# A change to a kernel

A Trainium2 kernel in raw Bass. Each change is traced through the code before it is run; then its result is given, and at the end why.

## The inputs

From the reference program:

~~~python
D_MODEL = 1024
BATCH = 1
SEQ = 512
DEPTH = 2
EPS = 1e-6
DA_HEADS = 8
DA_QK_DIM = 64
DA_V_DIM = 2 * DA_QK_DIM
DA_WIDTH = DA_HEADS * DA_V_DIM
Q_BLOCK = 128
ML_HEADS = 4
ML_QK_DIM = 128
ML_V_DIM = 256
ML_WIDTH = ML_HEADS * ML_V_DIM
ML_CHUNK = 128
CONV_WIDTH = 4
SG_GROUPS = 8
SG_CHUNK = 128
SG_WIDTH = 2 * D_MODEL
SG_GROUP_DIM = SG_WIDTH // SG_GROUPS
EVEN_SIZES = (
    DA_HEADS * 2 * DA_QK_DIM,
    DA_HEADS * 2 * DA_QK_DIM,
    DA_WIDTH,
    DA_WIDTH,
    2 * ML_HEADS * ML_QK_DIM,
    ML_WIDTH,
    ML_HEADS,
    ML_HEADS,
    ML_WIDTH,
    ML_WIDTH,
)
EVEN_IN = sum(EVEN_SIZES)
ODD_SIZES = (SG_WIDTH, SG_WIDTH, SG_WIDTH)
ODD_IN = sum(ODD_SIZES)
DEPTH_2 = 1
N_META = 16
CONV_WIDTH_2 = 3
D_CONV = D_MODEL
CONV_GROUPS = 16
SB_HEAD_DIM = 64
SB_HEADS = 16
D_ATTN = SB_HEADS * SB_HEAD_DIM
N_BRANCH = 2
D_IN = 3 * D_CONV + 3 * D_ATTN + N_BRANCH * D_MODEL
D_FF = 2816
RMS_EPS = 1e-6
_drawn_inputs = setup_inputs
def setup_inputs(seed=0):
    out = dict(first_inputs(seed))
    for name, value in second_inputs(seed + 1).items():
        if name != "x":
            out[name + "_2"] = value
    return out
def setup_inputs(seed=0):
    import zlib
    import numpy as np
    out = dict(_drawn_inputs(seed))
    spreads = {}
    factors = {'l0_b_igate': 64.0,
     'l0_conv_b': 3.16,
     'l0_lambda_q2': 5.565,
     'l0_lambda_k2': 27.493,
     'b_gate_2': 8.0,
     'l0_lambda_q1': 64.0,
     'l0_lambda_k1': 64.0}
    for name, (base, spread) in spreads.items():
        noise = np.random.default_rng([zlib.crc32(name.encode()), seed]).standard_normal(out[name].shape)
        drawn = base * np.exp(spread * noise) if base else spread * noise
        out[name] = __import__('jax').numpy.asarray(drawn.astype(out[name].dtype))
    for name, factor in factors.items():
        out[name] = (out[name] * factor).astype(out[name].dtype)
    return out
~~~

## The kernel

This version passes the check below. Parts that the changes do not touch are left out, as marked.

~~~python
import math
from contextlib import ExitStack
import concourse.bass as bass
from concourse import mybir
ALU = mybir.AluOpType
ACT = mybir.ActivationFunctionType
F32 = mybir.dt.float32
F32R = mybir.dt.float32r
BF16 = mybir.dt.bfloat16
AX_X = mybir.AxisListType.X
P = 128
EPS = 1e-6
# ... lines 13 to 24 left out
class Chain:
# ... lines 26 to 34 left out
    def done(self, rounds):
# ... lines 36 to 43 left out
):
    _, T, D = x.shape
    KD = D // P
    NT = T // P
    NM = meta_tokens_2.shape[0]
    TF = NM + T
    MA = 4
    A0 = NM - MA
    TA = TF - A0
    QD = l0_lambda_q1.shape[0]
# ... lines 54 to 59 left out
    NP = KD
# ... lines 61 to 88 left out
    for r, rows in enumerate(ROWS):
        at = 0
        for name, src in rows:
# ... lines 92 to 95 left out
    with ExitStack() as ctx:
        def sem(name):
            return ctx.enter_context(nc.semaphore(name))
        def sems(stage, names):
            return {n: sem(f"{stage}_{n}") for n in names.split()}
# ... lines 101 to 105 left out
        def sb(reg, name, shape, dt=F32):
            n = 2 if dt == BF16 else 4
            for s in shape[1:]:
                n *= s
            t = nc.alloc_sbuf_tensor_at(name, shape, dt, offset=reg[1])
            reg[1] += (n + 31) // 32 * 32
            assert reg[1] <= reg[2] + 31, (name, reg)
            return t
# ... lines 114 to 124 left out
        half = sb(const, "half", [P, 8])
# ... lines 126 to 166 left out
        B = region(2 * KD * TA * 4)
# ... lines 168 to 211 left out
        w_ = again(W)
# ... lines 213 to 216 left out
        vtok = sb(w_, "vtok", [P, 2, NT, P])
        tz = sb(w_, "tz", [P, T])
        zs = sb(w_, "zs", [P, 2, T])
        pr = sb(w_, "pr", [P, 2, T])
# ... lines 221 to 224 left out
        kl = [sb(r, f"kl{i}", [P, 2, T], F32R) for i, r in enumerate((a_, w_))]
        ysb = sb(again(W, 224352 - 187488), "ysb", [P, T])
        w_ = again(W)
# ... lines 228 to 245 left out
        w_ = again(W, 218272 - 187488)
# ... lines 247 to 254 left out
        m_to0 = sb(again(B, (KD + 4) * T * 4), "m_to0", [P, NT, 2 * P])
        gv = sb(again(A), "gv", [P, 2 * KD, NT, P])
        s_lo = sb(again(A), "s_lo", [P, 2 * KD, T], F32R)
        s_hi = sb(again(B), "s_hi", [P, 2 * KD, T], F32R)
        b_ = again(B)
        wsp = sb(b_, "wsp", [P, SG, P])
        w_ = again(W)
# ... lines 262 to 268 left out
        vb = sb(w_, "vb", [P, T])
        yb = sb(w_, "yb", [P, T])
        assert w_[1] <= W[0] + AT_W
        AB = [A[0], A[0], B[2]]
        gates = sb(AB, "gates", [P, 2, KD, TA])
        at_yc = AB[1]
        yc = sb(AB, "yc", [P, KD, TA])
# ... lines 276 to 281 stand in the diff
        c_lo = sb(X_, "c_lo", [P, KD, TA], F32R)
        AB = [A[0], A[0], B[2]]
# ... lines 284 to 291 stand in the diff
        s_vt = sb(w_, "s_vt", [P, 2, NT, P])
        s_vmp = sb(w_, "s_vmp", [P, 2, P])
        s_qm = sb(w_, "s_qm", [P, NP, MA])
        s_km = sb(w_, "s_km", [P, NP, NM])
        s_mT = sb(w_, "s_mT", [2 * NM, NP * MA])
        assert w_[1] <= W[0] + AT_W
        w_ = again(W, AT_W)
        s_vm = sb(w_, "s_vm", [2 * NM, NP, P])
        cb = sb(w_, "cb", [P, TA])
        s_e = sb(w_, "s_e", [P, 2, TF])
# ... lines 302 to 307 left out
        yf = sb([A[0], A[0], B[2]], "yf", [P, KF, T])
        w_ = again(W)
        f_u = sb(w_, "f_u", [P, 2, TA])
# ... lines 311 to 321 left out
        def bank(name, n=1):
            return ctx.enter_context(nc.psum_tensor(name, [P, n, 512], F32))
        pj = bank("pj", 2)
        zz = bank("zz", 2)
        tr = bank("tr", 2)
        tt, rb = tr[:, 0:1, :], tr[:, 1:2, :]
        oa = bank("oa", 2)
        oo, aux = oa[:, 0:1, :], oa[:, 1:2, :]
        rows_of = {0: (zz, oa, tr, zz), 1: (zz, pj, oa, tr), 2: (oa, zz, pj, tr), 3: (zz, oa, pj, tr), 4: (oa, tr, pj, zz)}
        FIRST_BANKS = [(oa[:, 0, :], pj[:, 0, :]), (oa[:, 1, :], pj[:, 1, :]), (zz[:, 0, :], oa[:, 0, :]),
                       (zz[:, 1, :], zz[:, 0, :])]
        FIRST_UP = [(oa[:, 0, :], pj[:, 0, :]), (oa[:, 1, :], pj[:, 1, :])]
# ... lines 334 to 340 left out
        S = sems("setup", "rows_in first_in meta_in zeros consts ones turned copied lam_step meta_step blank")
        N = sems("norm", "done summed power1 gained residual squared power2 scaled turned rounded split eps")
        gains_in = [sem(f"gains_in{q}") for q in range(5)]
        G = sems("gates", "copied moved_f step")
        DA = sems("diff", "qhi khi qk v vturned vtok tanh zs scores nmax exp probs turned probsT pv square o mean power "
                          "scaled oturned y yhi ylo")
        ML = sems("mlstm", "conv_in conv silu_t qk half vtok kturned ktok rows spread dmask products weights update state "
# ... lines 348 to 354 stand in the diff
        META_STEP = {name: i + 1 for i, name in enumerate(
            "even scores logs weights probs turned probsT values out".split())}
        HL = sems("halo", "step")
        SETUP_META = {name: i + 1 for i, name in enumerate("square power scaled turned rounded split".split())}
        HALO_STEP = {name: i + 1 for i, name in enumerate(
            "part kept whole added turned square1 sum1 mean1 power1 square2 sum2 mean2 power2 split".split())}
        FF = sems("ffn", "half u conv gelu y yhi ylo last last_sum last_gain")
# ... lines 362 to 367 left out
        HALF = [slice(0, TA // 2), slice(TA // 2, TA)]
        FULL = [slice(0, TF // 2), slice(TF // 2, TF)]
        HN, FN = TA // 2, TF // 2
# ... lines 371 to 445 left out
        def _(pool):
# ... lines 447 to 464 left out
            pool.affine_select(out=own_head[:, QD:P], in_=own_head[:, QD:P], compare_op=ALU.is_ge, fill=0.0, base=-NM,
                               pattern=[[0, QD]], channel_multiplier=1).then_inc(S["consts"], 1)
# ... lines 467 to 472 left out
            def power(mean, done, n):
                pool.wait_ge(mean, n)
                pool.tensor_tensor(rstd[:, 0:NT], ms[:, 0:NT], half[:, 0:NT], ALU.pow).then_inc(done, 1)
            eps = Chain(pool, N["eps"])
            def row_power(ready, n, dst, src, done):
                pool.wait_ge(ready, n)
                rows, width = src.shape
                eps(pool.tensor_scalar(src, src, EPS, None, ALU.add))
                pool.tensor_tensor(dst, src, half[0:rows, 0:width], ALU.pow).then_inc(done, 1)
# ... lines 482 to 536 left out
        def _(act):
# ... lines 538 to 548 left out
            def sum_row(q, t):
# ... lines 550 to 555 left out
                act.activation(scaled[q][:, t % 2, :], rows_of[q][t][:].rearrange("p b n -> p (b n)"), ACT.Square,
                               scale=D ** -0.5, accum_out=n_ms[:, t:t + 1]).then_inc(N["summed"], 1)
# ... lines 558 to 674 left out
            def taken(b):
# ... lines 676 to 685 left out
                else:
                    act.activation(m_to0[:, (b - 4) * 2:(b - 3) * 2, :], src.rearrange("p (t n) -> p t n", t=2), ACT.Tanh,
                                   scale=0.5).then_inc(ML["tanh_o"], 1)
# ... lines 689 to 719 left out
            def ml_tail(hd):
                for v in range(2):
                    act.wait_ge(ML["y"], hd * 2 + (v + 1))
                    act.activation(y_hi[:, bass.ds(hd * 2 + (KD + v), 1), :], m_y[:, v:v + 1, :],
                                   ACT.Copy).then_inc(ML["yhi"], 1)
# ... lines 725 to 731 left out
            def ml_tanh_z(hd, v):
                finished(M_0 + 6 + v, hd, 8)
                act.activation(m_tr[:], pj[:, (M_0 + 6 + v) % 2, :], ACT.Tanh, scale=0.5).then_inc(ML["tanh_z"], 1)
            def ml_head(hd):
# ... lines 736 to 744 left out
                act.activation(m_cvin[:, 0, KW - 1:KW - 1 + T], bk(0), ACT.Copy).then_inc(ML["conv_in"], 1)
# ... lines 746 to 748 left out
                act.activation(m_cvin[:, 1, KW - 1:KW - 1 + T], bk(1), ACT.Copy).then_inc(ML["conv_in"], 1)
                act.wait_ge(ML["conv"], hd * 2 + 1)
                act.activation(m_tcv[:, 0, :], m_cvo[:, 0, :], ACT.Tanh, scale=0.5).then_inc(ML["silu_t"], 1)
                begin(2)
                act.wait_ge(ML["conv"], hd * 2 + 2)
                act.activation(m_tcv[:, 1, :], m_cvo[:, 1, :], ACT.Tanh, scale=0.5).then_inc(ML["silu_t"], 1)
                act.wait_ge(ML["half"], hd * 2 + 1)
                act.activation(m_v[:, 0:2, 0:2 * P], by_token(2), ACT.Copy).then_inc(ML["vtok"], 1)
                finished(M_0 + 3, hd, 8)
                act.activation(m_v[:, 2:NT, 0:2 * P], by_token(3), ACT.Copy).then_inc(ML["vtok"], 1)
# ... lines 759 to 767 left out
                act.wait_ge(ML["half"], hd * 2 + 2)
                act.activation(m_to[:, 0:2, :], by_token(4), ACT.Tanh, scale=0.5).then_inc(ML["tanh_o"], 1)
                finished(M_0 + 5, hd, 8)
                act.activation(m_to[:, 2:NT, :], by_token(5), ACT.Tanh, scale=0.5).then_inc(ML["tanh_o"], 1)
# ... lines 772 to 814 left out
            def v_half(p):
                for t in range(NT):
                    if t < NT - 1:
                        act.wait_ge(SV["half"], (NT - 1) * p + t + 1)
# ... lines 819 to 832 left out
            def round_y(f):
                act.wait_ge(SU["y"], f + 1)
                act.activation(s_hi[:, bass.ds(f, 1), :], yb[:].unsqueeze(1), ACT.Copy).then_inc(SU["yhi"], 1)
            def uz(f, i, c, prev=True):
# ... lines 837 to 840 left out
                act.activation(ub[:], pj[:, (U_0 + c) % 2, :], ACT.Gelu_apprx_tanh).then_inc(SU["gelu"], 1)
                split(U_0 + c + 1 + AHEAD, i, 4)
                finished(U_0 + c + 1, i, 4)
                act.activation(zt[:], pj[:, (U_0 + c + 1) % 2, :], ACT.Tanh, scale=0.5).then_inc(SU["tanh"], 1)
# ... lines 845 to 869 left out
            def logs(pr, d, table=True):
                n, j = (d + 1) * P, pr * NT + d
# ... lines 872 to 880 left out
                link(act.activation(s_e[:, :, 0:NM + n], s_e[:, :, 0:NM + n], ACT.Exp, scale=-1.0))
                act.activation(s_e[:, :, 0:NM + n], s_e[:, :, 0:NM + n], ACT.Ln, bias=1.0).then_inc(MX["log"], 1)
            def weights(pr, d):
                n, j = (d + 1) * P, pr * NT + d
                act.wait_ge(MX["w"], j + 1)
                need(act, MX["turned"], j)
                act.activation(s_am[:], s_e[:, :, 0:NM], ACT.Exp)
                act.activation(s_a[:, :, 0:n], s_e[:, :, NM:NM + n], ACT.Exp).then_inc(MX["a"], 1)
            def take(t, p, par, hf, first, src=None):
                src = pj[:, hf, :] if src is None else src
# ... lines 891 to 899 stand in the diff
                        need(act, MX["conv"], p)
                        act.activation(s_v[:, 0:NM], src[:, 0:NM], ACT.Copy)
                    at = slice(NM + hf * FN, NM + (hf + 1) * FN)
                    ins, done = act.activation(s_v[:, at], src[:, 0:FN], ACT.Copy), "v"
                elif t == 3:
                    if hf == 0:
                        need(act, MX["conv"], p)
                    ins, done = act.activation(cb[:, HALF[hf]], src[:, 0:HN], ACT.Copy), "b"
                elif t == 4:
                    if hf == 0:
                        act.wait_ge(MX["vturned"], p + 1)
                    ins, done = act.activation(cx[:, KW2 - 1 + hf * HN:KW2 - 1 + (hf + 1) * HN], pj[:, hf, 0:HN],
                                               ACT.Copy), "c"
                else:
                    g = t - 6
                    ins = act.activation(gates[:, g, bass.ds(p, 1), HALF[hf]], pj[:, hf:hf + 1, 0:HN], ACT.Tanh,
                                         scale=0.5, bias=hbg[:, bass.ds(p + g * KD, 1)])
                    done = "g"
                ins.then_inc(MX[done], 1)
            def round_o(k):
                act.wait_ge(MX["yclo"], KD)
                act.wait_ge(MX["meta_step"], META_STEP["out"])
                act.wait_ge(MX["o"], k + 1)
                act.activation(a_hi[:, k, :], oT[:, k, :], ACT.Copy).then_inc(MX["ahi"], 1)
            def first_four():
                for t in range(NSLOT):
                    act.wait_ge(MX["half"], t + 1)
# ... lines 927 to 932 left out
            def pair(p, par, prev=True, prev2=True, first=False):
                for t in range(8):
# ... lines 935 to 941 left out
                    if t < 5:
                        act.wait_ge(MX["half"], p * 8 + (t + 1))
# ... lines 944 to 948 left out
                    if t > 5:
                        act.wait_ge(MX["half"], p * 8 + (t + 1))
# ... lines 951 to 962 left out
            for k in range(KD):
                act.wait_ge(MX["conv"], NP)
                act.activation(c_hi[:, k, :], yc[:, k, :], ACT.Copy).then_inc(MX["ychi"], 1)
            def branch(t):
                split(C_0 + t + AHEAD)
            def meta_logs():
                act.preload_act_table_set("natural_log_exp_and_others")
                act.wait_ge(MX["meta_step"], META_STEP["scores"])
                act.wait_ge(MX["probsT"], (NP - 1) * NT - 1)
# ... lines 972 to 983 left out
            act.wait_ge(MX["meta_step"], META_STEP["weights"])
# ... lines 985 to 1004 left out
            for f in range(KD):
# ... lines 1006 to 1011 left out
                act.activation(m_hi[:, f, :], gates[:, 1, f, :], ACT.Copy).then_inc(MX["mhi"], 1)
# ... lines 1013 to 1031 left out
            def first_ups():
                for f in range(2):
                    act.wait_ge(FF["half"], f + 1)
                    act.activation(f_u[:, f, HALF[0]], FIRST_UP[f][0][:, 0:HN], ACT.Copy).then_inc(FF["u"], 1)
                for f in range(2):
                    finished(F_0 + 2 * f)
                    act.activation(f_u[:, f, HALF[1]], FIRST_UP[f][1][:, 0:HN], ACT.Copy).then_inc(FF["u"], 1)
                    split(F_0 + 2 * f + NSLOT)
                    act.wait_ge(FF["conv"], f + 1)
# ... lines 1041 to 1043 left out
            def up(f, i, c):
                par = c // 2
                split(F_0 + c + AHEAD, i, 4)
                act.wait_ge(FF["conv"], f - 1)
                for hf in range(2):
                    if hf == 0:
                        act.wait_ge(FF["half"], f + 1)
                    else:
                        finished(F_0 + c, i, 4)
                    act.activation(f_u[:, par, HALF[hf]], pj[:, hf, 0:HN], ACT.Copy).then_inc(FF["u"], 1)
                split(F_0 + c + 1 + AHEAD, i, 4)
                act.wait_ge(FF["conv"], f + 1)
# ... lines 1056 to 1081 left out
            for nh in range(2):
# ... lines 1083 to 1085 left out
                act.activation(scaled[4][:, (NT - 1) % 2, nh * 512:(nh + 1) * 512], rows_of[4][NT - 1][:, nh, :], ACT.Square,
                               scale=D ** -0.5,
                               accum_out=n_ms[:, NT - 1 + nh * NT:NT + nh * NT]).then_inc(FF["last_sum"], 1)
        @block.tensor
        def _(pe):
# ... lines 1091 to 1129 left out
            def part(n, dst, hi, lo, tok, done=None, start=True):
                slot, _ = weight_slot(n, 0, 0)
                pe.wait_ge(lo_done, n + NSLOT + 1)
                for k in range(KD):
                    pe.matmul(dst, w_hi[:, slot, k, :], hi[:, k, tok], start=(start and k == 0), stop=False,
                              skip_group_check=True)
                    pe.matmul(dst, w_hi[:, slot, k, :], lo[:, k, tok], start=False, stop=False,
                              skip_group_check=True)
                    ins = pe.matmul(dst, w_lo[:, slot, k, :], hi[:, k, tok], start=False, stop=(k == KD - 1),
                                    skip_group_check=True)
# ... lines 1140 to 1234 left out
            def scores(hd, qt, par):
# ... lines 1236 to 1240 left out
                for c in range(2):
                    pe.matmul(zz[:, c, 0:n], q[:, c, new], k[:, c, 0:n], start=True, stop=False, skip_group_check=True)
                    pe.matmul(zz[:, c, 0:n], q[:, c, new], lo[:, c, 0:n], start=False, stop=False,
                              skip_group_check=True)
                for c in range(2):
                    ins = pe.matmul(zz[:, c, qt * P:n], ident_b[:], mask_le[:], start=False, stop=True,
                                    skip_group_check=True)
# ... lines 1248 to 1371 left out
            for c in range(NT):
                ins = pe.matmul(zz[:, 0, c * P:(c + 1) * P], ident_b[:], mask_ge[:], start=False, stop=(c == NT - 1),
                                skip_group_check=True)
# ... lines 1375 to 1405 left out
            for c, dst in enumerate((zz, tt, oo)):
                if c == 1:
                    pe.wait_ge(ML["weights"], 2)
# ... lines 1409 to 1412 left out
            pe.wait_ge(DA["vtok"], HD)
# ... lines 1414 to 1424 left out
            def ml_head(hd):
# ... lines 1426 to 1437 left out
                pe.wait_ge(ML["rows"], hd + 1)
                pe.matmul(tt[:, 0, :], m_sel[:], r_iw[:], start=True, stop=True).then_inc(ML["spread"], 1)
                pe.matmul(zz[:, 0, :], m_sel[:], r_nm[:], start=True, stop=True)
                for c in range(NT):
                    ins = pe.matmul(zz[:, 0, c * P:(c + 1) * P], ident_b[:], mask_ge[:], start=False, stop=(c == NT - 1),
                                    skip_group_check=True)
                ins.then_inc(ML["spread"], 1)
                pe.wait_ge(ML["qk"], hd * 2 + 2)
# ... lines 1446 to 1453 left out
                pe.wait_ge(ML["vtok"], hd * 2 + 1)
                tokens(4, hd, 8, 0)
                pe.wait_ge(ML["vtok"], hd * 2 + 2)
                pe.wait_ge(ML["weights"], hd * 2 + 2)
# ... lines 1458 to 1483 left out
                turns(tile0 + k0, pairs, hi, lo, [at(k0 + j) for j in range(NSLOT)], tok0, stop=True, done=N["done"],
                      ready=lambda j: ready(k0 + j), after=after, last_halves=last_halves)
# ... lines 1486 to 1508 left out
            ins.then_inc(SV["turned"], 1)
# ... lines 1510 to 1536 left out
            def halves(n, it, per, half_done, hi, lo, at, width, free, ready=None, middle=None):
                if ready:
# ... lines 1539 to 1541 left out
                    abreast(ready, [(n, pj[:, hf, 0:width], hi, lo, toks[hf], tile_done if hf else half_done)
# ... lines 1543 to 1546 left out
                for hf in range(2):
# ... lines 1548 to 1551 left out
                    dst = pj[:, hf, 0:width]
                    for k in range(KD):
                        pe.matmul(dst, w_hi[:, slot, k, :], hi[:, k, tok], start=(k == 0), stop=False)
                        pe.matmul(dst, w_hi[:, slot, k, :], lo[:, k, tok], start=False, stop=False)
                        ins = pe.matmul(dst, w_lo[:, slot, k, :], hi[:, k, tok], start=False, stop=(k == KD - 1))
                    ins.then_inc(tile_done if hf else half_done, 1)
            def pair_scores(pr, d, par):
                q0, n = MA + d * P, (d + 1) * P
                last = d == NT - 1
# ... lines 1561 to 1576 stand in the diff
                ins.then_inc(MX["z"], 1)
            def turn_pair(pr, d):
                j = pr * NT + d
                pe.wait_ge(MX["a"], j + 1)
                need(pe, MX["probsT"], j)
                pe.transpose(aux[0:2 * NM, 0, 512 - P:512], s_am[:].rearrange("p c n -> p (c n)"), ident[:])
# ... lines 1583 to 1585 left out
                ins.then_inc(MX["turned"], 1)
            def pair_values(pr, d, par):
                j, at = pr * NT + d, slice(d * P, (d + 1) * P)
                pe.wait_ge(MX["probsT"], j + 1)
                if d == 0:
                    pe.wait_ge(MX["vtok"], pr + 1)
                    need(pe, MX["o"], pr)
                pe.matmul(oo[:, 0, at], s_vmp[:, par, :], s_aTm[:], start=True, stop=False, skip_group_check=True)
                for k in range(d + 1):
                    for c in range(2):
                        r = slice(c * QD, (c + 1) * QD)
                        ins = pe.matmul(oo[r, 0, at], s_vt[:, par, k, r], s_aT[:, c, k, :], start=False, stop=(k == d),
                                        skip_group_check=True)
                ins.then_inc(MX["pv"], 1)
            def first_four(turn_v):
                pe.wait_ge(*x_ready(2, 1))
                for hf in range(2):
                    if hf:
# ... lines 1604 to 1610 stand in the diff
                        if hf and t == 3:
                            turn_v()
                        if hf == 0 and t == 2:
                            turn_row(2, 2)
                            turn_row(2, 3)
            def pair(p, par, prev=True, prev2=True, first=False):
# ... lines 1617 to 1630 stand in the diff
                            pe.wait_ge(MX["probsT"], p * NT - 3)
                        pe.transpose(rb[0:2 * NM, 0, 0:P], s_v[:, 0:2 * NM], ident[:])
                        for k in range(NT):
                            ins = pe.transpose(aux[:, 0, k * P:(k + 1) * P],
                                               s_v[:, 2 * NM + k * P:2 * NM + (k + 1) * P], ident[:])
                        ins.then_inc(MX["vturned"], 1)
                    if first and t < NSLOT:
                        if t == 0:
                            first_four(turn_v)
                    else:
                        at, width = (0, FN) if t in (1, 2) else (A0, HN)
                        halves(P_0 + t, p, 8, MX["half"], x_hi, x_lo, at, width, free,
                               middle=turn_v if t == 3 else None)
                    if t % 2 == 0:
# ... lines 1645 to 1652 left out
                        if t and prev:
                            if t == 4:
                                pe.wait_ge(MX["vtok"], p + 1)
                            turn_pair(p - 1, t // 2 - 1)
            def meta_queries(t, odd=None):
                heads = [(hh, hh // 2, slice(hh % 2 * QD, (hh % 2 + 1) * QD)) for hh in range(HS)]
                if t == 0:
                    if odd:
                        pe.wait_ge(MX["meta_step"], META_STEP["even"])
                    else:
                        pe.wait_ge(MX["vtok"], NP)
# ... lines 1664 to 1675 left out
                if t == 3:
                    pe.wait_ge(MX["meta_step"], META_STEP["probsT"])
# ... lines 1678 to 1685 left out
            def branch(t):
                def free(hf):
                    if t:
                        pe.wait_ge(MX["pc"], 2 * t - 1 + hf)
                    else:
                        pe.wait_ge(MX["g"], 4 * NP - 1 + hf)
                ready = None if t else (lambda k: pe.wait_ge(MX["yclo"], k + 1))
# ... lines 1693 to 1700 left out
            pe.wait_ge(MX["meta_step"], META_STEP["weights"])
# ... lines 1702 to 1721 left out
            def items(n, dst, ks, half_done=None):
                slot, _ = weight_slot(n, 0, 0)
                pe.wait_ge(lo_done, n + NSLOT + 1)
                for k in ks:
                    pe.wait_ge(MX["alo"], k + 1)
                    for hf in range(2):
                        to, tok = dst[:, hf, 0:HN], slice(hf * HN, (hf + 1) * HN)
                        pe.matmul(to, w_hi[:, slot, k, :], a_hi[:, k, tok], start=(k == 0), stop=False,
                                  skip_group_check=True)
                        pe.matmul(to, w_hi[:, slot, k, :], a_lo[:, k, tok], start=False, stop=False,
                                  skip_group_check=True)
                        ins = pe.matmul(to, w_lo[:, slot, k, :], a_hi[:, k, tok], start=False, stop=(k == KD - 1),
                                        skip_group_check=True)
                        if k == KD - 1:
                            ins.then_inc(tile_done if hf else half_done, 1)
            pe.wait_ge(MX["pc"], 2 * KD)
# ... lines 1738 to 1753 left out
            def halo(n, pair):
                for j in range(NSLOT):
                    slot, _ = weight_slot(n + j, 0, 0)
                    k = n + j - W_0
                    for nh in range(2):
                        w = slice(nh * (KD // 2), (nh + 1) * (KD // 2))
                        pe.matmul(pair[0:2 * MA, nh, :], mcat[:, k, :], w_hi[:, slot, w, :], start=(j == 0), stop=False,
                                  skip_group_check=True)
# ... lines 1762 to 1776 left out
            def halo_sum(n):
                pe.wait_ge(HL["step"], HALO_STEP[f"square{n + 1}"])
                pe.matmul(oa[:, 0, n * KD * MA:(n + 1) * KD * MA], ones[:], hl_s[:].rearrange("p k t -> p (k t)"),
                          start=True, stop=True, skip_group_check=True).then_inc(HL["step"], 1)
# ... lines 1781 to 1802 left out
                             slice(A0 + hf * HN, A0 + (hf + 1) * HN), tile_done if hf else FF["half"])
# ... lines 1804 to 1826 left out
        def _(dve):
# ... lines 1828 to 1951 left out
            def rest_q(hd, par):
                q = qs[par]
                dve.wait_ge(DA["qhi"], hd + 1)
                for c in range(2):
                    ins = dve.tensor_tensor(q[MAP[1 - c], c, :], pj[MAP[c], D_0 % 2, :], q[MAP[c], c, :].bitcast(F32),
                                            ALU.subtract)
                ins.then_inc(DA["qk"], 1)
            def rest_k(hd, par):
                dve.wait_ge(DA["khi"], hd + 1)
                for c, r in enumerate(MAP):
                    ins = dve.tensor_tensor(kl[par][r, c, :], pj[r, (D_0 + 1) % 2, :], km[par][r, c, :].bitcast(F32),
                                            ALU.subtract)
                ins.then_inc(DA["qk"], 1)
# ... lines 1965 to 2029 left out
                        dve.tensor_copy(vtok[:, par].rearrange("p a b -> p (a b)"), aux[:, 0, :]).then_inc(DA["vtok"], 1)
# ... lines 2031 to 2085 left out
            def conv(hd, c):
# ... lines 2087 to 2267 left out
            dve.tensor_scalar(ms[:, 0:NT], vsum[:], 1.0 / (2 * D), EPS, ALU.mult, ALU.add).then_inc(SV["mean"], 1)
            dve.wait_ge(SV["power"], 1)
            dve.wait_ge(SV["turned"], 1)
            dve.tensor_copy(wspT[:].rearrange("p g t -> p (g t)"), zz[:].rearrange("p b n -> p (b n)"))
            dve.wait_ge(SV["loaded"], 32)
            def rest_y(f):
                dve.wait_ge(SU["yhi"], f + 1)
                dve.tensor_tensor(s_lo[:, bass.ds(f, 1), :], yb[:].unsqueeze(1), s_hi[:, bass.ds(f, 1), :].bitcast(F32),
                                  ALU.subtract).then_inc(SU["ylo"], 1)
# ... lines 2277 to 2326 left out
            def weights(pr, d, middle=None, between=None, late=None):
                n, j = (d + 1) * P, pr * NT + d
                m = NM + n
                dve.wait_ge(MX["log"], j + 1)
                if d == NT - 2:
                    dve.tensor_copy(s_zm[:], zz[:, :, m:m + NM])
                if d < NT - 1:
                    parts = [(s_e[:, :, 0:m], zz[:, :, 0:m])]
                else:
                    parts = [(s_e[:, :, NM:m], zz[:, :, 0:n]), (s_e[:, :, 0:NM], s_zm[:])]
                for e, z in parts:
                    ins = dve.scalar_tensor_tensor(e, z, 0.0, e, ALU.max, ALU.add)
                link(ins)
                if middle:
                    middle()
                for c in range(2):
                    back = s_e[:, c, 0:m][:, ::-1]
                    ins = dve.tensor_tensor_scan(back, back, back, 0.0, ALU.add, ALU.max)
                    if between and c == 0:
                        between()
                link(ins)
                if late:
                    late()
# ... lines 2350 to 2355 stand in the diff
                need(dve, MX["pv"], j)
                dve.tensor_copy(s_aTm[0:2 * NM, :], aux[0:2 * NM, 0, 512 - P:512])
                dve.tensor_copy(s_aT[:, :, 0:d + 1, :].rearrange("p c a b -> p c (a b)"),
                                tr[:, :, 0:(d + 1) * P]).then_inc(MX["probsT"], 1)
            def copy_o(pr):
                dve.wait_ge(MX["pv"], pr * NT + NT)
                dve.tensor_copy(oT[:, bass.ds(pr, 1), MA:TA], oo[:, 0:1, :]).then_inc(MX["o"], 1)
            def gated(g, f, hf, done, src=None):
                src = pj if src is None else src
                dve.scalar_tensor_tensor(gates[:, g, f, HALF[hf]], gates[:, g, f, HALF[hf]], 1.0, src[:, hf, 0:HN],
                                         ALU.add, ALU.mult).then_inc(done, 1)
            def meta_queries(t):
                if t == 1:
                    dve.wait_ge(MX["meta_step"], META_STEP["logs"])
                    mz = aux[0:MA, 0, 0:HS * NM]
                    link(dve.scalar_tensor_tensor(s_me[:], mz, 0.0, s_me[:], ALU.max, ALU.add))
                    for hh in range(HS):
                        back = s_me[:, hh * NM:(hh + 1) * NM][:, ::-1]
                        ins = dve.tensor_tensor_scan(back, back, back, 0.0, ALU.add, ALU.max)
                    link(ins)
                    dve.tensor_tensor(s_me[:], mz, s_me[:], ALU.subtract).then_inc(MX["meta_step"], 1)
                if t == 3:
                    dve.wait_ge(MX["meta_step"], META_STEP["turned"])
# ... lines 2379 to 2383 left out
            def pair(p, par, prev=True, prev2=True, first=False, last=False):
                for t in range(8):
                    if t == 1 and prev2:
                        copy_turned(p - 2, NT - 1)
                    if t > 1 and t % 2 and prev:
                        copy_turned(p - 1, t // 2 - 1)
                    if t == 3 and prev2:
# ... lines 2391 to 2401 stand in the diff
                            dve.memset(s_vmp[:], 0.0)
                            link(dve.memset(s_aTm[:], 0.0))
                        if prev2:
                            dve.wait_ge(MX["pv"], (p - 1) * NT)
                        dve.tensor_tensor(s_vmp[0:2 * NM, par, :], rb[0:2 * NM, 0, 0:P], own_head[:], ALU.mult)
                        dve.tensor_tensor(s_vm[:, bass.ds(p, 1), :], rb[0:2 * NM, 0:1, 0:P], own_head[:].unsqueeze(1),
                                          ALU.mult)
                        dve.tensor_copy(s_vt[:, par].rearrange("p a b -> p (a b)"), aux[:, 0, :]).then_inc(MX["vtok"], 1)
                    if t == 5:
                        def conv_in(hf):
                            dve.wait_ge(MX["c"], p * 2 + (hf + 1))
                            if hf == 0:
                                dve.wait_ge(MX["half"], p * 8 + 6)
                            else:
                                finished(P_0 + 5, p, 8)
                            at = slice(KW2 - 1 + hf * HN, KW2 - 1 + (hf + 1) * HN)
                            dve.tensor_tensor(cx[:, at], cx[:, at], pj[:, hf, 0:HN], ALU.mult).then_inc(MX["x"], 1)
                        conv_in(0)
                        if prev:
                            weights(p - 1, t // 2, late=lambda: conv_in(1))
                        else:
                            conv_in(1)
# ... lines 2424 to 2429 stand in the diff
                        dve.wait_ge(MX["x"], p * 2 + 2)
                        own = yc[:, bass.ds(p, 1), :]
                        link(dve.tensor_scalar(own, cx[:, KW2 - 1:KW2 - 1 + TA].unsqueeze(1),
                                               column("cw2", p + (KW2 - 1) * KD), None, ALU.mult))
                        for j in range(KW2 - 1):
                            link(dve.scalar_tensor_tensor(own, cx[:, j:j + TA].unsqueeze(1), column("cw2", p + j * KD), own,
                                                          ALU.mult, ALU.add))
                        dve.wait_ge(MX["b"], p * 2 + 2)
                        dve.tensor_tensor(own, own, cb[:].unsqueeze(1), ALU.mult).then_inc(MX["conv"], 1)
            def rest_o(k):
                dve.wait_ge(MX["ahi"], k + 1)
                dve.tensor_tensor(a_lo[:, k, :], oT[:, k, :], a_hi[:, k, :].bitcast(F32),
                                  ALU.subtract).then_inc(MX["alo"], 1)
            def rest_conv():
                for k in range(KD):
                    dve.wait_ge(MX["ychi"], k + 1)
                    dve.tensor_tensor(c_lo[:, k, :], yc[:, k, :], c_hi[:, k, :].bitcast(F32),
                                      ALU.subtract).then_inc(MX["yclo"], 1)
            def branch_half(t, hf):
                if hf == 0:
                    dve.wait_ge(MX["half"], 8 * NP + t + 1)
# ... lines 2451 to 2511 left out
            for f in range(KD):
                if f > 2:
                    split(A_0 + f + AHEAD)
                for hf in range(2):
                    if hf == 0:
                        dve.wait_ge(MX["half"], 8 * NP + KD + f + 1)
# ... lines 2518 to 2525 left out
                dve.tensor_tensor(gates[:, 1, f, :], gates[:, 1, f, :], gates[:, 0, f, :], ALU.add).then_inc(MX["pa"], 1)
# ... lines 2527 to 2531 left out
            def halo_mean(n):
                dve.wait_ge(HL["step"], HALO_STEP[f"sum{n + 1}"])
                dve.tensor_reduce(hl_ms[:, n, :], oa[:, 0, n * KD * MA:(n + 1) * KD * MA].rearrange(
                    "p (k t) -> p t k", t=MA), AX_X, ALU.add).then_inc(HL["step"], 1)
# ... lines 2536 to 2538 left out
            def halo_whole():
                dve.wait_ge(HL["step"], HALO_STEP["whole"])
                dve.tensor_tensor(hl_t[:], hl_t[:], zz[0:2 * MA].rearrange("p b n -> p (b n)"),
                                  ALU.add).then_inc(HL["step"], 1)
            def halo_turned():
                dve.wait_ge(HL["step"], HALO_STEP["turned"])
# ... lines 2545 to 2553 left out
            def halo_split():
# ... lines 2555 to 2559 left out
                dve.tensor_tensor(x_lo[:, :, A0:NM], hl_g[:], x_hi[:, :, A0:NM].bitcast(F32),
                                  ALU.subtract).then_inc(HL["step"], 1)
# ... lines 2562 to 2686 left out
~~~

## The check

Each version is built for the chip and then run in the instruction-level simulator with its race detector on. The run must end, and the outputs must be finite and agree with the reference within bounds. A version can fail by a data race, a semaphore race, a deadlock, NaN or inf, wrong values, a read of memory that it has not written, or a refusal by the build. The simulator fills memory that was never written with NaN and refuses most reads of bytes that still belong to an earlier tile.

## Change 1, to the kernel above

~~~diff
--- before.py
+++ after.py
@@ -276,6 +276,7 @@
         at_o = AB[1]
         oT = sb(AB, "oT", [P, KD, TA])
         a_hi = sb([at_yc, at_yc, B[2]], "a_hi", [P, KD, TA], F32R)
+        s_ql = sb([at_o, at_o + 6 * TA * 4, B[2]], "s_ql", [P, 2, TA], F32R)
         a_lo = sb([at_o, at_o, B[2]], "a_lo", [P, KD, TA], F32R)
         X_ = again(X)
         c_hi = sb(X_, "c_hi", [P, KD, TA], F32R)
@@ -284,8 +285,9 @@
         m_hi = sb(AB, "m_hi", [P, KD, TA], F32R)
         m_lo = sb(AB, "m_lo", [P, KD, TA], F32R)
         w_ = again(W)
-        s_q = sb(w_, "s_q", [P, 2, TA])
-        s_k = sb(w_, "s_k", [P, 2, TF])
+        s_qh = sb(w_, "s_qh", [P, 2, TA], F32R)
+        s_kh = sb(w_, "s_kh", [P, 2, TF], F32R)
+        s_kl = sb(w_, "s_kl", [P, 2, TF], F32R)
         cx = sb([w_[0], w_[1], w_[2]], "cx", [P, TA + KW2 - 1])
         w_[1] += 32
         s_v = sb(w_, "s_v", [P, NM + TF])
@@ -348,7 +350,7 @@
                            "num recip tanh_o g square mean power scaled yturned tanh_z zs y yhi ylo")
         SV = sems("spatial", "loaded masked turned half gelu sums mean power")
         SU = sems("gating", "gelu tanh z scaled mixed y yhi ylo")
-        MX = sems("mix", "half q k v b c x g conv vturned vtok z log w a turned probsT pv o ychi yclo pc "
+        MX = sems("mix", "half q k ql kl v b c x g conv vturned vtok z log w a turned probsT pv o ychi yclo pc "
                          "meta_step ahi alo pa mhi mlo")
         GATE_STEP = {name: i + 1 for i, name in enumerate("f log rows weights turned columns floors".split())}
         LAM_STEP = {name: i + 1 for i, name in enumerate("dots products exp lam".split())}
@@ -891,9 +893,9 @@
                 if t == 0:
                     if not first and hf == 0:
                         act.wait_ge(MX["z"], (p - 1) * NT)
-                    ins, done = act.activation(s_q[:, par, HALF[hf]], src[:, 0:HN], ACT.Copy, scale=QD ** -0.5), "q"
+                    ins, done = act.activation(s_qh[:, par, HALF[hf]], src[:, 0:HN], ACT.Copy, scale=QD ** -0.5), "q"
                 elif t == 1:
-                    ins, done = act.activation(s_k[:, par, FULL[hf]], src[:, 0:FN], ACT.Copy), "k"
+                    ins, done = act.activation(s_kh[:, par, FULL[hf]], src[:, 0:FN], ACT.Copy), "k"
                 elif t == 2:
                     if hf == 0:
                         need(act, MX["vturned"], p)
@@ -1561,16 +1563,19 @@
                 meta = 0 if last else NM
                 rows = [slice(c * QD, (c + 1) * QD) for c in range(2)]
                 if d == 0:
-                    pe.wait_ge(MX["q"], pr * 2 + 2)
-                    pe.wait_ge(MX["k"], pr * 2 + 2)
+                    pe.wait_ge(MX["ql"], pr * 2 + 2)
+                    pe.wait_ge(MX["kl"], pr * 2 + 2)
                 need(pe, MX["w"], pr * NT + d)
-                for c, r in enumerate(rows):
-                    pe.matmul(zz[:, c, 0:meta + n], s_q[r, par, q0:q0 + P], s_k[r, par, NM - meta:NM + n],
-                              start=True, stop=False, skip_group_check=True)
+                terms = ((s_qh, s_kh), (s_qh, s_kl), (s_ql, s_kh))
+                for i, (q, k) in enumerate(terms):
+                    for c, r in enumerate(rows):
+                        pe.matmul(zz[:, c, 0:meta + n], q[r, par, q0:q0 + P], k[r, par, NM - meta:NM + n],
+                                  start=(i == 0), stop=False, skip_group_check=True)
                 if d == NT - 2:
-                    for c, r in enumerate(rows):
-                        pe.matmul(zz[:, c, NM + n:2 * NM + n], s_q[r, par, q0 + P:q0 + 2 * P], s_k[r, par, 0:NM],
-                                  start=False, stop=False, skip_group_check=True)
+                    for q, k in terms:
+                        for c, r in enumerate(rows):
+                            pe.matmul(zz[:, c, NM + n:2 * NM + n], q[r, par, q0 + P:q0 + 2 * P], k[r, par, 0:NM],
+                                      start=False, stop=False, skip_group_check=True)
                 for c in range(2):
                     ins = pe.matmul(zz[:, c, meta + d * P:meta + n], ident_b[:], mask_lt[:], start=False, stop=True,
                                     skip_group_check=True)
@@ -1604,7 +1609,7 @@
                         pe.wait_ge(*x_ready(2, NT - 1))
                     for t in range(NSLOT):
                         if hf and t >= 2:
-                            pe.wait_ge(MX["q" if t == 2 else "v"], 1)
+                            pe.wait_ge(MX["ql" if t == 2 else "v"], 1)
                         at, width = (0, FN) if t in (1, 2) else (A0, HN)
                         part(P_0 + t, FIRST_BANKS[t][hf][:, 0:width], x_hi, x_lo,
                              slice(at + hf * width, at + (hf + 1) * width), tile_done if hf else MX["half"])
@@ -1617,14 +1622,14 @@
                 for t in range(8):
                     def free(hf):
                         if first and t == NSLOT:
-                            pe.wait_ge(MX["qk"[hf]], 2)
+                            pe.wait_ge(MX[("ql", "kl")[hf]], 2)
                         elif t == 0:
                             if not first:
                                 pe.wait_ge(MX["g"], p * 4 + (hf - 1))
                         elif t == 7:
                             pe.wait_ge(MX["g"], p * 4 + (hf + 1))
                         else:
-                            pe.wait_ge(MX["qkvbcx"[t - 1]], p * 2 + (hf + 1))
+                            pe.wait_ge(MX[("ql", "kl", "v", "b", "c", "x")[t - 1]], p * 2 + (hf + 1))
                     def turn_v():
                         pe.wait_ge(MX["v"], p * 2 + 2)
                         if prev:
@@ -2350,6 +2355,16 @@
                 for e, z in parts:
                     ins = dve.tensor_tensor(e, z, e, ALU.subtract)
                 ins.then_inc(MX["w"], 1)
+            def rest_q(p, par, hf, src=None):
+                dve.wait_ge(MX["q"], p * 2 + (hf + 1))
+                src = pj[:, hf, :] if src is None else src
+                dve.scalar_tensor_tensor(s_ql[:, par, HALF[hf]], src[:, 0:HN], QD ** -0.5,
+                                         s_qh[:, par, HALF[hf]].bitcast(F32), ALU.mult, ALU.subtract).then_inc(MX["ql"], 1)
+            def rest_k(p, par, hf, src=None):
+                dve.wait_ge(MX["k"], p * 2 + (hf + 1))
+                src = pj[:, hf, :] if src is None else src
+                dve.tensor_tensor(s_kl[:, par, FULL[hf]], src[:, 0:FN], s_kh[:, par, FULL[hf]].bitcast(F32),
+                                  ALU.subtract).then_inc(MX["kl"], 1)
             def copy_turned(pr, d):
                 j = pr * NT + d
                 dve.wait_ge(MX["turned"], j + 1)
@@ -2391,11 +2406,26 @@
                         copy_o(p - 2)
                     if not first or t:
                         split(P_0 + t + AHEAD, p, 8)
+                    if t == 0:
+                        if first:
+                            rest_q(0, 0, 0, FIRST_BANKS[0][0])
+                            rest_k(0, 0, 0, FIRST_BANKS[1][0])
+                            rest_q(0, 0, 1, FIRST_BANKS[0][1])
+                        else:
+                            rest_q(p, par, 0)
+                            rest_q(p, par, 1)
+                    if t == 1 and first:
+                        rest_k(0, 0, 1, FIRST_BANKS[1][1])
+                    elif t == 1 and not prev:
+                        rest_k(p, par, 0)
+                        rest_k(p, par, 1)
                     if t == 2:
-                        dve.wait_ge(MX["q"], p * 2 + 1)
-                        dve.wait_ge(MX["k"], p * 2 + 1)
-                        dve.tensor_copy(s_qm[:, bass.ds(p, 1), :], s_q[:, par:par + 1, 0:MA])
-                        dve.tensor_copy(s_km[:, bass.ds(p, 1), :], s_k[:, par:par + 1, 0:NM])
+                        dve.wait_ge(MX["ql"], p * 2 + 1)
+                        dve.wait_ge(MX["kl"], p * 2 + 1)
+                        dve.tensor_tensor(s_qm[:, bass.ds(p, 1), :], s_qh[:, par:par + 1, 0:MA].bitcast(F32),
+                                          s_ql[:, par:par + 1, 0:MA].bitcast(F32), ALU.add)
+                        dve.tensor_tensor(s_km[:, bass.ds(p, 1), :], s_kh[:, par:par + 1, 0:NM].bitcast(F32),
+                                          s_kl[:, par:par + 1, 0:NM].bitcast(F32), ALU.add)
                     if t == 3:
                         dve.wait_ge(MX["vturned"], p + 1)
                         if first:
@@ -2424,6 +2454,9 @@
                     elif t == 7 and last:
                         weights(p - 1, NT - 1, middle=rest_conv, between=lambda: branch_half(0, 0),
                                 late=lambda: branch_half(0, 1))
+                    elif t == 1 and prev:
+                        weights(p - 1, 0, late=lambda: rest_k(p, par, 0))
+                        rest_k(p, par, 1)
                     elif t % 2 and prev:
                         weights(p - 1, t // 2)
                     if t == 6:
~~~

### Trace

1. The diff, in order.
   - SBUF: `s_ql` [P,2,TA] F32R at `at_o + 6 * TA * 4`, over `oT` slots 6 and 7.
   - SBUF in W: `s_q`/`s_k` become `s_qh`/`s_kh` (F32R); `s_kl` is added.
   - Semaphores `ql` and `kl` are added.
   - ACT `take`: q and k now go to `s_qh` and `s_kh`.
   - PE `pair_scores`: three terms per score, with waits on `ql`/`kl`.
   - PE `first_four` waits on `ql` in place of `q`; `free` uses `ql`/`kl`.
   - DVE: `rest_q` and `rest_k` read the projection banks and write `s_ql`/`s_kl`. They are called at t = 0 and t = 1, and through `late` of `weights(p-1, 0)`.
   - DVE t == 2: `s_qm` and `s_km` become sums of the two parts.

2. Sizes. With KD = 8, NM = 16, T = 512: TF = 528, A0 = 12, TA = 516, HN = 258, FN = 264. `s_kl` adds 4224 bytes. The W items before the assert are 4128 + 4224 + 4224 + 32 + 2176 + 4096 + 1024 + 128 + 512 + 128 = 20672. `AT_W` is on a left-out line, so the assert cannot be decided here.

3. Does `s_ql` clash with `oT`? It covers slots 6 (par 0) and 7 (par 1). `copy_o(p - 2)` within pair 7 reaches only slot 5. `copy_o` writes slot 6 after `MX["pv"]` reaches 28, and slot 7 after 32, each after that pair's scores. Par 0 is last used by pair 6 and par 1 by pair 7. At the start, these bytes lie over the tail of `s_hi`. The first `rest_q` waits on `q`, whose ACT copy waits on `half`, from matmuls issued after the spatial output product. The Trainium skill's tensor-engine page states that MATMULs complete in program order, which closes this for the readers on PE.

4. Are the matmuls right? At d = 2, n = 384 and the main terms write columns 0:400 of each `zz` bank, and the extra terms 400:416. Only i = 0 has `start`, and c selects a separate bank. The extra columns' bits are cleared by that start, so their first term overwrites and the other two add. At d = 3 the width is 512. Both operands are F32R. The score arithmetic holds.

5. Steady pair p, banks of `pj`. `rest_q(p, par, hf)` waits `q >= 2p + hf + 1`, reads `pj[:, hf]` and increments `ql`. PE tile 1 waits `ql >= 2p + hf + 1`; tile 2 waits the same count of `kl`. ACT has finished the bank before DVE reads it, and DVE before PE rewrites it. For p = 3 the values are 7 and 8.

6. Can `late=lambda: rest_k(p, par, 0)` lock? DVE needs `k` from tile 1, which needs `ql`, already given at t = 0. `MX["w"]` for (p-1, 0) comes after this. PE's tile 1 does not wait on that `w`. ACT's placement of its `weights` call is left out; it would have to come before the k copy to form a cycle, and no printed line puts it there.

7. WAR on `s_ql`/`s_kl` two pairs later: ACT's t = 0 copy waits `z >= (p - 1) * NT`, all scores of pair p-2. DVE waits for that copy, and for k the later ACT copy. The `s_qm` sum needs only columns 0:4, in half 0, covered by `ql >= 2p + 1`; `s_km` likewise by `kl`.

8. First pair, banks. `FIRST_BANKS` gives tile 0: `oa[0]`, `pj[0]`; tile 1: `oa[1]`, `pj[1]`; tile 2: `zz[0]`, `oa[0]`; tile 3: `zz[1]`, `zz[0]`. New DVE readers are `oa[0]`, `oa[1]`, `pj[0]` and `pj[1]`.
   - `oa[0]`: reused by tile 2 half 1, after `ql >= 1`. Ordered.
   - `pj[0]` and `pj[1]`: reused by tile 4, after `ql >= 2` and `kl >= 2`. Ordered.
   - `oa[1]`: this is `aux`. The question is who overwrites it first.

9. `turn_v` is called in `first_four` at hf = 1, t = 3. It does `pe.wait_ge(MX["v"], p * 2 + 2)`, skips the `prev` wait for pair 0, transposes into `rb`, then four times into `aux[:, 0, k * P:(k + 1) * P]`, filling all of `oa[1]`. Before the change the only reader of tile 1 half 0 was ACT's k copy, issued before the v copies, so `v >= 2` covered it. The new reader is DVE's `rest_k(0, 0, 0, FIRST_BANKS[1][0])`, reading `oa[:, 1, 0:264]` and incrementing `kl` to 1.

10. Is there a wait that orders it? DVE issues `rest_q` half 0 (`ql` = 1), `rest_k` half 0 (`kl` = 1), `rest_q` half 1 (`ql` = 2). PE's half 1 waits up to the transposes are `x_ready(2, 3)`, `ql >= 1`, `v >= 1`, the `lo_done` waits in `part` and `v >= 2`. `ql >= 1` is met by the instruction before `rest_k`, so it does not cover it. The first `kl` wait on PE is `free` for tile 4, after `turn_v`.

11. Could `lo_done` cover it? Tile 3 half 0 also needs its split weights, and is issued before any half 1. DVE's `rest_q` half 1 needs PE's half 1, and the first DVE split inside pair 0 follows that at t = 1. So tile 3's weights must have been split before `rest_k`'s position, or PE and DVE would wait on each other. The `x_ready` wait likewise precedes the half 1 that DVE needs at t = 0. `v` comes from ACT; the left-out split and load lines could give it an indirect dependence on DVE, but the printed ones do not.

12. Remaining operands: `rest_q` and `rest_k` have one PSUM input and one SBUF input, and write SBUF; VectorE may do that. The sums at t = 2 read SBUF only. Tile 4 and the last pair's t = 7 branch keep their order.

13. Weighing. Values, score accumulation, steady bank reuse and `oT` aliasing hold. What stays open is PE's `aux` transposes in pair 0 against DVE's read of `oa[1]`, with no printed `kl` wait between them. In time the DVE read is probably long finished, so values would likely be right, but the order is missing. The forecast is a data race on that PSUM bank; the remaining doubt is an indirect order through left-out lines.

Verdict before the run: it fails with a data race (chance of passing: 33 in 100).

### Result

The version failed with a data race.

~~~text
PsumBankConflict: PSUM bank conflict (core 0): PE WRITE(oa) and the earlier DVE READ(oa) both use PSUM bank 7, partitions 0-31, and nothing orders them: the earlier instruction is DVE instruction #877 and engine PE is only synchronized with DVE instructions through #876.
Prior Instruction I-14180 : DVE TensorTensor wait:S[mix_k]>=1 out=[dt.float32r@s_kl_191_set:[[1056, 128], [1, 264]]] in=[dt.float32@oa_set+512:[[1024, 128], [1, 264]], dt.float32@s_kh_190_set:[[1056, 128], [1, 264]]] op=AluOpType.subtract  update:S[mix_kl]++1
Current Instruction I-6655 :  PE Matmult out=[dt.float32@oa_set+512:[[1024, 128], [1, 128]]] in=[dt.float32@ident_49_set:[[128, 128], [1, 128]], dt.float32@s_v_193_set+32:[[544, 128], [1, 128]]] start_tensor_calc=True stop_tensor_calc=True is_transpose=True tile_size=(128, 128) tile_position=(0, 0) 
~~~

## Trying a fix

Steps 9, 10 and 13 found it: DVE #877 is `rest_k(0, 0, 0, FIRST_BANKS[1][0])` reading `oa_set+512`; PE I-6655 is `turn_v`'s first `aux` transpose, synchronized only through #876. PE needs `kl >= 1` before `turn_v()`; only `first_four` lacks it, since steady pairs pass tile 2's `kl` wait.

~~~diff
--- before.py
+++ after.py
@@ -1615,4 +1615,5 @@
                              slice(at + hf * width, at + (hf + 1) * width), tile_done if hf else MX["half"])
                         if hf and t == 3:
+                            pe.wait_ge(MX["kl"], 1)
                             turn_v()
                         if hf == 0 and t == 2:
~~~

The first `kl` increment is DVE #877's own, so the wait orders its read before all four `aux` transposes. It cannot lock: `rest_k` half 0 needs only `k >= 1`, from tile 1 half 0, issued earlier by PE. The second increment follows the first on DVE, so the count is safe. What remains is a later fault that this stop hid, such as ACT's left-out placement of calls against `late` of `weights`, or the numeric bounds. Chance of passing: 87 in 100.

The patched version passed the check.

The pass confirms that one wait closes the race and that it neither deadlocks nor uncovers another fault in the check; the patched version was not run on a chip. The patch cures the fault. It gives up only the freedom of `turn_v` in pair 0 to start before the read ends. The forecast's "needs only `k >= 1`" leaves out that DVE first issues `rest_q` half 0, which waits `q >= 1`.

## Why change 1 failed

The deciding rule is in the Trainium skill's page on PSUM: the hardware does not arbitrate, and a TensorE write meeting a VectorE read at the same time in one bank and one 32-partition quadrant is an error, so the two must be ordered. Before the change ACT's k copy was the bank's only reader for tile 1 half 0, and `v >= 2` covered it. A chip is exposed too; whether the two would overlap in time is not run.

The trace in hindsight. Step 10 decided it, on the bank found in step 9: `ql >= 1` "is met by the instruction before `rest_k`". The bank map in step 8, the 20672 bytes of step 2 and the columns 0:400 and 400:416 of step 4 recount correctly.

Step 2 left the space assert open, step 6 left ACT's placement of `weights` open, and step 11 left an indirect order through the split and load lines open. The first result settles the last: no such order existed. The build and pass of the patched version, which adds only one wait, settle steps 2 and 6 for the check. Step 13's remark that the read is "probably long finished" is a guess that no run shows.

To carry over. When a second engine becomes a reader of a PSUM bank, check every later access of that bank by another engine, the first-trip special banks included, for an order after the new read. A wait on the new reader's own increment gives it, and so does a wait on something that is itself ordered after that read. A wait on the old reader alone, or on an earlier increment of the new reader's engine, does not.
